# A change to a kernel

A Trainium2 kernel in raw Bass. Each change is traced through the code before it is run; then its result is given, and at the end why.

## The inputs

From the reference program:

~~~python
D_MODEL = 1024
BATCH = 1
SEQ = 256
DEPTH = 1
N_MOD = 6
EPS = 1e-6
GM_CHUNK = 128
GM_HEAD = 128
GM_GROUPS = D_MODEL // GM_HEAD
GM_WIDTH = GM_GROUPS * GM_HEAD
SSM_INNER = 2 * D_MODEL
SSM_HEAD_DIM = 64
SSM_HEADS = SSM_INNER // SSM_HEAD_DIM
SSM_GROUPS = 8
SSM_STATE = 128
SSM_CONV = 4
SSM_CHUNK = 128
CONV_DIM = SSM_INNER + 2 * SSM_GROUPS * SSM_STATE
D_FF = 4 * D_MODEL
IN_SIZES = (GM_WIDTH, GM_WIDTH, SSM_INNER, CONV_DIM, SSM_HEADS, D_MODEL, D_MODEL)
IN_WIDTH = sum(IN_SIZES)
DEPTH_2 = 2
N_MIXERS = 3
D_FF_2 = 2816
LN_EPS = 1e-5
DEEPNORM_ALPHA = (2 * DEPTH_2) ** 0.25
DEEPNORM_BETA = (8 * DEPTH_2) ** -0.25
A_HEADS = 8
A_HEAD_DIM = D_MODEL // A_HEADS
MOBA_BLOCK = 256
MOBA_TOPK = 3
MOBA_Q_CHUNK = 32
REL_BUCKETS = 32
REL_MAX_EXACT = REL_BUCKETS // 2
REL_MAX_DIST = 128
POOL_WINDOWS = (2, 4, 8, 16)
POOL_GROUP = D_MODEL // len(POOL_WINDOWS)
C_HEADS = 4
C_HEAD_DIM = D_MODEL // C_HEADS
C_CONV = 4
C_CHUNK = 64
_drawn_inputs = setup_inputs
def setup_inputs(seed=0):
    out = dict(first_inputs(seed))
    for name, value in second_inputs(seed + 1).items():
        if name != "x":
            out[name + "_2"] = value
    return out
def setup_inputs(seed=0):
    import zlib
    import numpy as np
    out = dict(_drawn_inputs(seed))
    spreads = {}
    factors = {'b_mod': 3.4,
     'gm_norm_w': 22.004,
     'gm_bs': 4.761,
     'conv_b': 8.0,
     'd_skip': 6.682,
     'ssm_norm_w': 6.571,
     'rel_bias_2': 4.799}
    for name, (base, spread) in spreads.items():
        noise = np.random.default_rng([zlib.crc32(name.encode()), seed]).standard_normal(out[name].shape)
        drawn = base * np.exp(spread * noise) if base else spread * noise
        out[name] = jnp.asarray(drawn.astype(out[name].dtype))
    for name, factor in factors.items():
        out[name] = (out[name] * factor).astype(out[name].dtype)
    return out
~~~

## The kernel

This version passes the check below. Parts that the changes do not touch are left out, as marked.

~~~python
import concourse.bass as bass
from concourse import mybir
from contextlib import ExitStack
F32 = mybir.dt.float32
F32R = mybir.dt.float32r
ACT = mybir.ActivationFunctionType
ALU = mybir.AluOpType
AX = mybir.AxisListType
P = 128
T = 256
TT = T // P
D = 1024
# ... lines 13 to 27 left out
SSM_GROUPS = 8
# ... lines 29 to 115 left out
PAIRS = 2 * SSM_GROUPS
# ... lines 117 to 131 left out
def two_blocks(nc, panels, x_in, c_in, cols_in, heads_in, ws_in, bs_in, wdt_in, rel_in, onehot_in, inv_in,
               skew, cum_rows, out):
    ctx = ExitStack()
    with ctx:
# ... lines 136 to 141 left out
        XS = sb("XS", [P, KD, 2, T])
# ... lines 143 to 167 left out
        v_nat = sb("v_nat", [P, KD, TT, P], F32, sgu)
# ... lines 169 to 191 left out
        dtv = sb("dtv", [P, 5, TT, 32], F32, phase)
# ... lines 193 to 213 left out
        v_tok = sb("v_tok", [P, TT, D], F32, attn)
# ... lines 215 to 229 left out
        banks = ctx.enter_context(nc.psum_tensor("banks", [P, 2 * BANKS, CHUNK], F32))
# ... lines 231 to 242 left out
        S = {n: sem(n) for n in (
# ... lines 244 to 248 left out
            "wdt_hi wdt_lo dt_raw dt_y dt_exp dt_one dt_ln dt_ea dt_a bs_clear bs_rounded bs_split y_log cum_done cum_got cum_copied cum_stored decay_gaps "
# ... lines 250 to 331 left out
        def run(eng, s, split, take_up):
            kb, n, kind = STAGES[s][1:4]
            if kb == 8:
                def body(g, u, turn):
# ... lines 336 to 339 left out
                    elif last:
# ... lines 341 to 364 left out
        def _(sp):
# ... lines 366 to 372 left out
            for q in range(RAW, len(PLAN) + RAW):
# ... lines 374 to 376 left out
                elif name == "mod":
# ... lines 378 to 396 left out
        def _(pool):
# ... lines 398 to 415 left out
            pool.wait_ge(S["bs_clear"], 1)
            pool.dma_start(bs[0:1, :], bs_in).then_inc(S["ws_loaded"], 16)
            pool.dma_start(bs[32:33, :], bs_in).then_inc(S["ws_loaded"], 16)
            pool.wait_ge(S["rev_copied"], HEADS // 2)
            pool.wait_ge(S["rev_other"], HEADS // 2)
            pool.dma_start(skew.rearrange("q (h t) -> q h t", t=BIAS_COLS), rev[:, :, :]).then_inc(S["rev_stored"], 16)
            pool.wait_ge(S["ws_loaded"], 48)
            pool.affine_select(out=ws[:, :, :], in_=ws[:, :, :], compare_op=ALU.is_ge, fill=0.0, base=0,
                               pattern=[[0, KD], [1, P]], channel_multiplier=-1).then_inc(S["ws_masked"], 1)
            pool.tensor_copy(ones_r[:, :], ones[0:33, :]).then_inc(S["bs_rounded"], 1)
            pool.tensor_copy(bs_r[:, :], bs[:, :]).then_inc(S["bs_rounded"], 1)
            pool.wait_ge(S["bs_rounded"], 2)
            pool.tensor_tensor(bs_r[32:33, :], bs[32:33, :], bs_r[32:33, :], ALU.subtract).then_inc(S["bs_split"], 1)
            pool.wait_ge(S["bs_split"], 1)
            pool.wait_ge(S["squares"], 2 * KD)
            pool.tensor_tensor(sq[:, 0:4, :], sq[:, 0:4, :], sq[:, 4:8, :], ALU.add).then_inc(S["v_folded"], 1)
            pool.wait_ge(S["v_folded"], 1)
            pool.tensor_tensor(sq[:, 0:2, :], sq[:, 0:2, :], sq[:, 2:4, :], ALU.add).then_inc(S["v_folded"], 1)
            def gating(m):
                pool.wait_ge(S["y_skip"], m + 1)
                pool.tensor_tensor(xbc[:, m, :], xbc[:, m, :], z_t[:, m, :], ALU.mult).then_inc(S["y_gated"], 1)
                pool.wait_ge(S["y_gated"], m + 1)
                if m >= 4:
                    pool.wait_ge(S["y_sums"], m // 2 - 1)
                pool.tensor_tensor(sq[:, m % 4, :], xbc[:, m, :], xbc[:, m, :], ALU.mult).then_inc(S["y_sq"], 1)
            def squares_added(g):
                at = 2 * (g % 2)
                pool.wait_ge(S["y_sq"], 2 * (g + 1))
                pool.tensor_tensor(sq[:, at, :], sq[:, at, :], sq[:, at + 1, :], ALU.add).then_inc(S["y_added"], 1)
            def y_lo(g):
                two = slice(2 * g, 2 * g + 2)
                pool.wait_ge(S["y_hi"], g + 1)
                pool.tensor_tensor(YB[:, two, 1, :], xbc[:, two, :], YB[:, two, 0, :], ALU.subtract)\
                    .then_inc(S["y_lo"], 1)
            def rows_in(n):
                pair = cum_rows[2 * n:2 * n + 2, :].rearrange("(o h) t -> o (h t)", o=1)
                pool.dma_start(rows[:, n % ROW_SLOTS, :], pair.to_broadcast([P, 6 * P])).then_inc(rows_landed[n % ROW_SLOTS], 16)
            pool.wait_ge(S["cum_copied"], 1)
            pool.dma_start(cum_rows, cum_row[:, :]).then_inc(S["cum_stored"], 16)
            pool.wait_ge(S["cum_stored"], 16)
            for n in range(ROW_SLOTS):
                rows_in(n)
            pool.wait_ge(S["mod_turned"], len(MOD_ORDER))
            pool.memset(causal, 1.0).then_inc(S["causal_clear"], 1)
            pool.wait_ge(S["causal_clear"], 1)
            diagonal = causal.rearrange("p (a i) -> p a i", i=P)[:, 0:3:2, :]
# ... lines 462 to 474 stand in the diff
            squares_added(SSM_GROUPS - 2)
            gating(PAIRS - 1)
            y_lo(3)
            squares_added(SSM_GROUPS - 1)
            for g in range(4, SSM_GROUPS):
                y_lo(g)
            pool.wait_ge(half_used, 2 * FIRST_PANEL[INDEX["out"]])
            row = HEADS * BIAS_COLS - 1
            skewed = skew.rearrange("q n -> (q n)")[P - 1:P - 1 + P * row].rearrange("(q n) -> q n", n=row)
            for h in range(HEADS):
                pool.dma_start(near[:, h, :], skewed[:, h * BIAS_COLS:h * BIAS_COLS + T]).then_inc(S["near_loaded"], 16)
            def add_first_group(n):
                k = n - 2
                done = BANKS * SUMMED_AHEAD.index(NORMED[k])
                pool.wait_ge(taken, FIRST_GROUP[INDEX[NORMED[k]]] + 1)
                pool.wait_ge(S["squares"], KD * n + BANKS)
                pool.wait_ge(S["stat_sums"], n)
                total = part[:, :, :]
                for b in range(1, 5):
                    if b > 1:
                        pool.wait_ge(S["norm_part"], done + b - 1)
                    if b >= BANKS:
                        pool.wait_ge(S["squares"], KD * n + b + 1)
                    pool.tensor_tensor(total, XS[:, 0, :, :] if b == 1 else total, XS[:, b, :, :], ALU.add)\
                        .then_inc(S["norm_part"], 1)
            pool.wait_ge(half_used, 2 * FIRST_PANEL[INDEX["ff1"]])
            pool.dma_start(inv[:, :, :], inv_in).then_inc(S["inv_loaded"], 16)
            add_first_group(3)
            for i in range(6):
                if NORMED[i + 2] in SUMMED_AHEAD:
                    add_first_group(4 + i)
                if NORMED[i + 2] == "down2":
                    pool.wait_ge(half_used, 2 * FIRST_PANEL[INDEX["pool_in"]])
                    pool.memset(pu[:, :, 0:PAD], 0.0).then_inc(S["pads_clear"], 1)
                    pool.memset(pw[:, :, 0:PAD], 0.0).then_inc(S["pads_clear"], 1)
                if i < 5:
                    pool.wait_ge(S["norm_lo"], KD * (4 + i))
                for m in range(KD if i < 5 else 0):
                    at = COLS["ln_b"] + KD * i + m
                    pool.tensor_scalar(xb[:, m, :], xb[:, m, :], cols[:, at:at + 1], None, ALU.add)\
                        .then_inc(S["norm_x"], 1)
        @block.tensor
        def _(pe):
            def products(group_u, q, panel_slot, operand, k, starts, stops, chunks=range(4), ready=None, rounded=None, each=None,
                         blocks=range(BANKS)):
                def product(b, c):
                    acc = banks[:, BANKS * group_u + b, 0:T]
                    at = c * CHUNK + b * P
                    kk = k + c - chunks[0]
# ... lines 524 to 543 left out
                if each is not None:
                    pe.wait_ge(panel_lo, 2 * q + 1)
                    for b in blocks:
                        for c in range(4):
# ... lines 548 to 552 left out
                            elif c == 3:
# ... lines 554 to 726 left out
            def dt_projection():
                pe.wait_ge(S["wdt_lo"], 1)
                for t in range(TT):
# ... lines 730 to 742 left out
            def v_turned(j):
# ... lines 744 to 746 left out
                for m in (2 * j, 2 * j + 1):
                    for t in range(TT):
                        last = pe.transpose(banks[:, 5 + j % 3, (m % 2 * TT + t) * P:(m % 2 * TT + t + 1) * P],
# ... lines 750 to 752 left out
            def v_mixed(j):
# ... lines 754 to 757 left out
                whole = banks[:, MIX_BANK[j], :].rearrange("p (m t i) -> p m t i", m=2, t=TT)
                biases = bs_r[:, 2 * j * P:(2 * j + 2) * P].rearrange("q (m i) -> q m i", m=2)
                pe.matmul(whole, ones_r[:, :], biases.unsqueeze(2).to_broadcast([33, 2, TT, P]), start=True, stop=False)
                for m in (2 * j, 2 * j + 1):
                    for t in range(TT):
# ... lines 763 to 765 left out
            def running_sums():
                a_v = dtv[:, 3, :, :]
                pe.wait_ge(S["dt_a"], 1)
                pe.wait_ge(S["sgu_y"], 4)
                pe.matmul(banks[:, 5, 0:32], tri[:, :], a_v[:, 0, :], start=True, stop=True)
                pe.matmul(banks[:, 5, 32:64], ones[:, :], a_v[:, 0, :], start=True, stop=False)
                pe.matmul(banks[:, 5, 32:64], tri[:, :], a_v[:, 1, :], start=False, stop=True)
                pe.matmul(banks[0:32, 6, 0:P], a_v[:, 0, :], tri[:, :], start=True, stop=True)
                second = banks[0:32, 6, P:3 * P].rearrange("q (a i) -> q a i", a=2)
                pe.matmul(second, a_v[:, 0, :], ones[:, :].unsqueeze(1).to_broadcast([P, 2, P]), start=True, stop=False)
                pe.matmul(second, a_v[:, 1, :], tri[:, :].unsqueeze(1).to_broadcast([P, 2, P]),
# ... lines 777 to 817 left out
                    running_sums()
            B = xbc[:, 16:24, :]
            C = xbc[:, 24:32, :]
            def scores_and_tokens(g):
                if g:
                    pe.wait_ge(S["cb_copied"], g)
                pe.matmul(banks[:, 6, 0:T], B[:, g, 0:P], C[:, g, :], start=True, stop=True)
                pe.matmul(banks[:, 6, T:3 * P], B[:, g, P:T], C[:, g, P:T], start=True, stop=True)\
                    .then_inc(S["cb_done"], 1)
                if g:
                    pe.wait_ge(S["xdt_done"], 2 * g)
                for t in range(TT):
                    for m in range(2):
                        last = pe.transpose(banks[:, 4, (2 * t + m) * P:(2 * t + m + 1) * P],
                                            xbc[:, 2 * g + m, t * P:t * P + P], ident[:, :])
                last.then_inc(S["xt_done"], 1)
            def head_outputs(n):
                g = n // 2
                pe.wait_ge(S["m_done"], n + 1)
                pe.wait_ge(S["xdt_done"], 2 * (g + 1))
                if n >= 2:
                    pe.wait_ge(S["y_skip"], n - 1)
                m_of = decay(n)
                for r in range(2):
                    to = banks[HP * r:HP * r + HP, output_bank(n), 0:T]
                    cut = slice((n % 2 * 2 + r) * HP, (n % 2 * 2 + r + 1) * HP)
                    pe.matmul(to, xdt(g, 0)[:, cut], m_of[:, r * 3 * P:r * 3 * P + T], start=True, stop=False)
                    last = pe.matmul(to[:, P:T], xdt(g, 1)[:, cut], m_of[:, r * 3 * P + T:(r + 1) * 3 * P],
                                     start=False, stop=True)
                last.then_inc(S["y_done"], 1)
            def group_sums(g):
                pe.wait_ge(S["y_added"], g + 1)
                if g:
                    pe.wait_ge(S["y_var"], g)
                pe.matmul(banks[:, 3, 0:T], gmean_w[:, :], sq[:, 2 * (g % 2), :], start=True, stop=True)\
                    .then_inc(S["y_sums"], 1)
            pe.wait_ge(S["cum_copied"], 1)
            pe.wait_ge(S["cum_got"], 1)
            pe.wait_ge(S["mod_taken"], 12)
            pe.wait_ge(S["silu_done"], SSM_GROUPS - 1)
            for n in range(PAIRS):
                if n == 8:
                    pe.wait_ge(S["silu_done"], SSM_GROUPS)
                if n % 2 == 0:
                    scores_and_tokens(n // 2)
                for q, half in fill_halves(n):
# ... lines 864 to 871 stand in the diff
                if n == 1:
                    pe.wait_ge(S["y_skip"], PAIRS - 1)
# ... lines 874 to 881 stand in the diff
            stats(2, False, "out")
            busy_border("out")
            stage_k8("ff1", H, norm_block(1), hi_block(1))
            stage_long("ff2", HH, 32, operand_of("ff1", 4))
            stats(3, False, "ff2")
            busy_border("ff2")
            norm = [4]
            def feed_forward(i):
                stage_k8(f"gu{i}", H, norm_block(norm[0] - 2), hi_block(norm[0] - 2))
                stage_long(f"down{i}", HH, 22, operand_of(f"gu{i}", 2))
                stats(norm[0], True, f"down{i}")
                if i < 3:
                    busy_border(f"down{i}")
                norm[0] += 1
            feed_forward(0)
            stage_k8("qk", H, norm_block(norm[0] - 2), hi_block(norm[0] - 2))
            def value_half(g, p, half):
                q = FIRST_PANEL[INDEX["vals"]] + 2 * g + p
                pe.wait_ge(panel_lo, 2 * q + half + 1)
                if p == 0 and half == 0:
                    pe.wait_ge(taken, FIRST_GROUP[INDEX["att_out"]] - 1 + g)
                for t in range(TT):
                    to, tokens = banks[:, value_bank(g, t), :], slice(t * P, t * P + P)
                    for c in (2 * half, 2 * half + 1):
                        k, w = 4 * p + c, slice(c * CHUNK, c * CHUNK + CHUNK)
                        pe.matmul(to, H[:, k, 0, tokens], w_lo[:, q % SPLIT, w], start=k == 0, stop=False)
                        pe.matmul(to, H[:, k, 1, tokens], w_hi[:, q % SPLIT, w], start=False, stop=False)
                        last = pe.matmul(to, H[:, k, 0, tokens], w_hi[:, q % SPLIT, w], start=False, stop=k == KD - 1)
                last.then_inc(half_used, 1)
            def out_half(g, p, half):
                q = FIRST_PANEL[INDEX["att_out"]] + 2 * p + g
                pe.wait_ge(panel_lo, 2 * q + half + 1)
                for b in range(BANKS):
                    acc = banks[:, FAR + b, 0:T] if g else banks[:, NEAR + b // 2, b % 2 * T:b % 2 * T + T]
                    for c in (2 * half, 2 * half + 1):
                        k, at = 4 * p + c, c * CHUNK + b * P
                        if b == 0:
                            pe.wait_ge(S["o_lo"], k + 1)
                        pe.matmul(acc, w_lo[:, q % SPLIT, at:at + P], AO[:, k, 0, :],
                                  start=k == 0 and (g == 1 or b % 2 == 0), stop=False)
                        pe.matmul(acc, w_hi[:, q % SPLIT, at:at + P], AO[:, k, 1, :], start=False, stop=False)
                        last = pe.matmul(acc, w_hi[:, q % SPLIT, at:at + P], AO[:, k, 0, :], start=False,
                                         stop=k == KD - 1 and (g == 1 or b % 2 == 1))
                last.then_inc(half_used, 1)
            def att_scores(h):
                if h == 0:
# ... lines 928 to 1001 left out
        def _(act):
# ... lines 1003 to 1147 left out
            def logs_and_roots():
# ... lines 1149 to 1151 left out
                act.activation(dtv[:, 0, :, :], dtv[:, 0, :, :], ACT.Exp).then_inc(S["dt_exp"], 1)
# ... lines 1153 to 1156 left out
            def dt_log():
                act.wait_ge(S["dt_one"], 1)
                act.activation(dtv[:, 0, :, :], dtv[:, 0, :, :], ACT.Ln).then_inc(S["dt_ln"], 1)
# ... lines 1160 to 1183 left out
                    conv_silu(owed)
                    owed = None
                if ends and name == "v":
                    v_squares(g, 0)
                    v_squares(g, 1)
                if ends and name == "xbc":
                    owed = GROUP_ORDER["xbc"].index(g)
                if after == ("u", 1, 1):
                    logs_and_roots()
                if after == ("z", 0, 0):
                    dt_log()
                if after == ("z", 1, 0):
                    sgu_rounded(0)
                    sgu_rounded(1)
                if after == ("z", 1, 1):
                    sgu_rounded(2)
                    sgu_rounded(3)
            conv_silu(owed)
            def decay_gaps(n):
                act.wait_ge(rows_landed[n % ROW_SLOTS], 16 * (n // ROW_SLOTS) + 16)
                for r in range(2):
                    h = 2 * n + r
                    for t, (at, size) in enumerate(((0, T), (T, P))):
                        gaps = rows[:, n % ROW_SLOTS, 3 * P * r + at:3 * P * r + at + size]
                        act.activation(gaps, gaps, ACT.Relu, bias=dtv[:, 4, t, h:h + 1], scale=-1.0)\
                            .then_inc(S["decay_gaps"], 1)
            def decays(n):
                act.wait_ge(S["decay_gaps"], 4 * (n + 1))
                if n < 2:
                    act.wait_ge(S["silu_done"], SSM_GROUPS - 1 + n)
                if n >= 2:
                    act.wait_ge(S["y_done"], n - 1)
                act.activation(decay(n), rows[:, n % ROW_SLOTS, :], ACT.Exp, scale=-1.0).then_inc(S["exp_done"], 1)
            def y_roots(first, count):
                act.wait_ge(S["y_var"], first + count)
                at = first % 4
                if first == 0:
                    act.preload_act_table_set("natural_log_exp_and_others")
                act.activation(st[:, at:at + count, :], st[:, at:at + count, :], ACT.Ln).then_inc(S["y_log"], count)
                act.wait_ge(S["y_log"], first + count)
                act.activation(st[:, at:at + count, :], st[:, at:at + count, :], ACT.Exp, scale=-0.5)\
                    .then_inc(S["y_root"], count)
            def y_hi(g):
                act.wait_ge(S["y_f"], 2 * (g + 1))
                act.activation(YB[:, 2 * g:2 * g + 2, 0, :], xbc[:, 2 * g:2 * g + 2, :], ACT.Copy).then_inc(S["y_hi"], 1)
            act.wait_ge(S["sgu_lo"], 4)
# ... lines 1230 to 1237 stand in the diff
                    name, g, p = DENSE[q]
                    if p == 1 and half == 1 and name in ("gate_a", "gate_b"):
                        for h in range(2):
                            evict(gate_a if name == "gate_a" else gate_b, ACT.Tanh, name, g, h, 0.5)
                if n == 11:
                    y_roots(0, 4)
                if n >= 13:
                    y_hi(n - 13)
            y_hi(3)
            y_roots(4, 2)
            for q in range(AT["branch_ssm", 0, 0], len(DENSE)):
                name, g, p = DENSE[q]
                n = q - AT["branch_ssm", 0, 0]
                for half in range(2):
                    split_half(q + SPLIT, half)
                for half in range(2):
                    if p == 3:
                        view = MX[:, BANKS * g + 2 * half:BANKS * g + 2 * half + 2, 0, :]
                        act.wait_ge(S["mix_sum"], 2 * g + half + 1)
                        act.activation(view, ev8[:, BANKS * g + 2 * half:BANKS * g + 2 * half + 2, :], ACT.Copy, scale=0.5)\
                            .then_inc(operand_hi, 1)
                if n in (2, 3):
                    y_roots(4 + n, 1)
                if n in HIDDEN_BEHIND:
                    y_hi(4 + HIDDEN_BEHIND.index(n))
            stage("out", squares_post)
            border_root(2, False, "out")
            norm_rounded(1, ev8, mod[:, 24:32], "out")
            stage("ff1", relu2_post)
            stage("ff2", squares_post)
            border_root(3, False, "ff2")
            norm_rounded(2, xb, None, "ff2")
            norms = [3]
            def layer_norm(stage_name, last=False):
                border_root(norms[0] + 1, True, stage_name)
                at = COLS["ln_b"] + KD * (norms[0] - 3)
                if not last:
                    norm_rounded(norms[0], xb, cols[:, at:at + KD], stage_name)
                else:
                    for m in range(KD):
                        act.wait_ge(S["norm_y"], KD * norms[0] + m + 1)
                        act.activation(xb[:, m, :], xb[:, m, :], ACT.Identity, bias=cols[:, at + m:at + m + 1])\
                            .then_inc(S["norm_x"], 1)
                norms[0] += 1
            def feed_forward(i, last=False):
                load_table(ACT.Silu)
# ... lines 1284 to 1303 left out
            for i in range(14):
# ... lines 1305 to 1308 left out
                if i in (3, 7):
                    for t in range(TT):
# ... lines 1311 to 1372 left out
        def _(vec):
# ... lines 1374 to 1417 left out
            def glu_post(s, g, G):
                vec.wait_ge(activated, before("activated", s) + g + 1)
                vec.scalar_tensor_tensor(ev[:, G, 0:2, :], ev[:, G, 0:2, :], 0.5,
                                         banks[:, BANKS * G + 2:BANKS * G + BANKS, 0:T], ALU.mult, ALU.mult)\
                    .then_inc(taken, 1)
                lo_into(HH[:, 0:22, :, :], 2)(s, g, G)
            def relu2_post(s, g, G):
                vec.wait_ge(activated, before("activated", s) + g + 1)
                vec.tensor_tensor(ev[:, G, :, :], group_banks(G), ev[:, G, :, :], ALU.mult).then_inc(taken, 1)
                lo_into(HH[:, :, :, :])(s, g, G)
            def deep_x(m, e):
                return vec.scalar_tensor_tensor(xb[:, m, :], xb[:, m, :], ALPHA, e, ALU.mult, ALU.add)
            def gated_x(col):
                def new_x(m, e):
                    return vec.scalar_tensor_tensor(xb[:, m, :], e, mod[:, col + m:col + m + 1], xb[:, m, :],
                                                    ALU.mult, ALU.add)
# ... lines 1434 to 1480 left out
            def variance(n, mean, eps, stage=None):
# ... lines 1482 to 1489 left out
                elif stage in NORMED:
# ... lines 1491 to 1496 left out
            def apply_norm(k, dest, scale, bias, stage_name, mean=False, operand=True):
                def scaled(m):
                    if mean:
                        vec.wait_ge(S["norm_centred"], KD * (k - 3) + m + 1)
                    vec.scalar_tensor_tensor(dest[:, m, :], xb[:, m, :], scale[:, m:m + 1], st[:, 2, :], ALU.mult,
                                             ALU.mult).then_inc(S["norm_y"], 1)
# ... lines 1503 to 1528 left out
            def mod_sums(j, p):
# ... lines 1530 to 1534 left out
                for c in range(4):
                    weights, by = raw[:, q % RAW, c * CHUNK:c * CHUNK + CHUNK], c_r[:, 4 * p + c, 0:1]
                    if c == 0 and p == 0:
                        step(vec.tensor_scalar(to, weights, by, None, ALU.mult))
                    elif c < 3:
                        step(vec.scalar_tensor_tensor(to, weights, by, to, ALU.mult, ALU.add))
                    else:
                        vec.scalar_tensor_tensor(to, weights, by, to, ALU.mult, ALU.add).then_inc(S["mod_summed"], 1)
# ... lines 1543 to 1552 left out
            def x_scaled(m):
                vec.scalar_tensor_tensor(ev8[:, m, :], xb[:, m, :], mod[:, KD + m:KD + m + 1], st[:, 2, :], ALU.mult,
                                         ALU.mult).then_inc(S["norm_y"], 1)
# ... lines 1556 to 1561 left out
                    if m is not None:
                        x_scaled(m)
                    if m != blocks[0]:
                        x_rest(blocks[-1] if m is None else m - 1)
            vec.memset(tiny[:, :], 1.0).then_inc(S["tiny_set"], 1)
            vec.wait_ge(S["rel_loaded"], 32)
            vec.wait_ge(S["rel_masked"], 1)
            vec.tensor_copy(rel_r[:, 0, :], rel[:, :]).then_inc(S["rel_hi"], 1)
            vec.tensor_copy(onehot_r[:, :], onehot[:, :]).then_inc(S["rel_split"], 1)
            vec.wait_ge(S["rel_hi"], 1)
            vec.tensor_tensor(rel_r[:, 1, :], rel[:, :], rel_r[:, 0, :], ALU.subtract).then_inc(S["rel_split"], 1)
            for h in range(1, HEADS, 2):
                vec.wait_ge(S["rev_done"], h + 1)
                vec.tensor_copy(rev[:, h, :], banks[:, 2, :]).then_inc(S["rev_other"], 1)
            vec.wait_ge(S["squares"], KD)
            step(vec.tensor_tensor(sq[:, 0:4, :], sq[:, 0:4, :], sq[:, 4:8, :], ALU.add))
            vec.tensor_tensor(sq[:, 0:2, :], sq[:, 0:2, :], sq[:, 2:4, :], ALU.add).then_inc(S["x_folded"], 1)
            vec.wait_ge(S["params_loaded"], 16)
            mod_rowed(2)
            variance(0, False, EPS, "x")
            inverse_root(0)
            mod_rowed(0)
            mod_column(2)
            vec.wait_ge(S["mod_taken"], 1)
            x_scaled(0)
            x_scaled(1)
            mod_column(0)
            vec.wait_ge(S["mod_taken"], 2)
            split_half(0, 0)
            x_rest(0)
            x_rest(1)
            split_half(0, 1)
            x_normed(range(2, BANKS))
            split_half(1, 0)
            split_half(1, 1)
            vec.wait_ge(S["wdt_hi"], 1)
            vec.tensor_tensor(wdt_r[:, :, 1, :], wdt[:, :, :], wdt_r[:, :, 0, :], ALU.subtract).then_inc(S["wdt_lo"], 1)
            split_half(2, 0)
            split_half(2, 1)
            mod_rowed(3)
            mod_sums(1, 0)
            mod_sums(1, 1)
            mod_column(3)
            split_half(3, 0)
            mod_column(1)
            vec.wait_ge(S["mod_taken"], 4)
# ... lines 1608 to 1614 stand in the diff
                step(vec.tensor_copy(scratch, raw_dt[:, :, 1, :]))
                step(vec.tensor_tensor(y_v, raw_dt[:, :, 0, :], scratch, ALU.add))
                step(vec.tensor_tensor(y_v, y_v, heads[:, 0, :].unsqueeze(1).to_broadcast([P, TT, 32]), ALU.add))
                vec.scalar_tensor_tensor(scratch, y_v, -1.0, y_v, ALU.mult, ALU.min).then_inc(S["dt_y"], 1)
                vec.wait_ge(S["dt_y"], 1)
                vec.engine_nop().then_inc(S["dt_got"], 1)
            def dt_plus_one():
                vec.wait_ge(S["dt_exp"], 1)
                vec.tensor_scalar(scratch, scratch, 1.0, None, ALU.add).then_inc(S["dt_one"], 1)
            def dt_and_a():
                vec.wait_ge(S["dt_ln"], 1)
                step(vec.scalar_tensor_tensor(dt_v, y_v, 0.0, scratch, ALU.max, ALU.add))
                vec.wait_ge(S["dt_ea"], 1)
                vec.scalar_tensor_tensor(a_v, dt_v, -1.0, ea[:, :].unsqueeze(1).to_broadcast([P, TT, 32]),
# ... lines 1629 to 1635 stand in the diff
                for m in range(KD):
                    at = COLS["gm_norm"] + m
                    vec.scalar_tensor_tensor(v_t[:, m, :], v_t[:, m, :], cols[:, at:at + 1], st[:, 2, :], ALU.mult,
                                             ALU.mult).then_inc(S["sgu_vn"], 1)
            def sgu_gated(j):
                two = slice(2 * j, 2 * j + 2)
                vec.wait_ge(S["sgu_mix"], j + 1)
                mixed = banks[:, (6, 7, 5, 6)[j], :].rearrange("p (m t) -> p m t", m=2)
                vec.tensor_tensor(u_t[:, two, :], mixed, u_t[:, two, :], ALU.mult).then_inc(S["sgu_y"], 1)
            def sgu_rest(j):
                two = slice(2 * j, 2 * j + 2)
                vec.wait_ge(S["sgu_hi"], j + 1)
                vec.tensor_tensor(YA[:, two, 1, :], u_t[:, two, :], YA[:, two, 0, :], ALU.subtract).then_inc(S["sgu_lo"], 1)
            def other_taps(g, h):
                n = GROUP_ORDER["xbc"].index(g)
                bank = PLAN_BANKS["xbc", g][h]
                for tap in range(CONV - 2, -1, -1):
                    back = CONV - 1 - tap
                    if back == 1:
                        vec.wait_ge(S["conv_first"], BANKS * n + 2 * h + 2)
                    else:
                        vec.wait_ge(S["conv_tap"], 2 * (CONV - 2) * n + (CONV - 2) * h + back - 1)
                    for b in (2 * h, 2 * h + 1):
                        w = COLS["conv_w"] + CONV * (BANKS * g + b) + tap
                        last = vec.scalar_tensor_tensor(ev[:, n % 2, b, back:T], banks[:, bank, b % 2 * T:b % 2 * T + T - back],
                                                        cols[:, w:w + 1], ev[:, n % 2, b, back:T], ALU.mult, ALU.add)
                    last.then_inc(S["conv_tap"] if tap else half_taken["xbc"], 1)
            turned = 4
            for q in range(AT["u", 0, 0], FILL):
                name, g, p = DENSE[q]
                after = (name, g, p)
                place = PLAN.index(after)
                if after == ("z", 0, 0):
                    dt_plus_one()
                if after == ("z", 1, 0):
                    sgu_gated(0)
                    sgu_gated(1)
                if after == ("z", 1, 1):
                    sgu_gated(2)
                    sgu_gated(3)
                for half in range(2):
                    split_half(q + SPLIT, half)
                    if name == "xbc" and p == 1:
                        other_taps(g, half)
                    if half == 0 and turned < 12 and PLAN.index(("mod", MOD_ORDER[turned], 1)) < place:
                        mod_column(MOD_ORDER[turned])
# ... lines 1682 to 1701 left out
            def decayed_scores(n):
# ... lines 1703 to 1705 left out
                vec.tensor_tensor(two, two, cb[:, n // 2 % 2, :].unsqueeze(1).to_broadcast([P, 2, 3 * P]),
                                  ALU.mult).then_inc(S["m_done"], 1)
            def causal_scores(g):
# ... lines 1709 to 1711 left out
                vec.tensor_tensor(cb[:, g % 2, :], banks[:, 6, 0:3 * P], causal, ALU.mult).then_inc(S["cb_copied"], 1)
            def tokens_times_dt(g):
# ... lines 1714 to 1716 left out
                for t in range(TT):
                    vec.tensor_tensor(xdt(g, t).rearrange("p (h d) -> p h d", h=4),
                                      banks[:, 4, t * T:t * T + T].rearrange("p (h d) -> p h d", h=4),
                                      dtv[:, 2, t, 4 * g:4 * g + 4].unsqueeze(2).to_broadcast([P, 4, HP]),
                                      ALU.mult).then_inc(S["xdt_done"], 1)
            def skip(m):
                at = COLS["d_skip"] + m
                vec.wait_ge(S["y_done"], m + 1)
                vec.scalar_tensor_tensor(xbc[:, m, :], xbc[:, m, :], cols[:, at:at + 1], banks[:, output_bank(m), 0:T],
                                         ALU.mult, ALU.add).then_inc(S["y_skip"], 1)
            def y_variance(g):
                vec.wait_ge(S["y_sums"], g + 1)
                if g >= 4:
                    vec.wait_ge(S["y_f"], 2 * (g - 3))
                vec.tensor_scalar(st[:, g % 4, :], banks[:, 3, 0:T], EPS, None, ALU.add).then_inc(S["y_var"], 1)
            def y_normed(g):
                vec.wait_ge(S["y_root"], g + 1)
                for m in (2 * g, 2 * g + 1):
                    at = COLS["ssm_norm"] + m
                    vec.scalar_tensor_tensor(xbc[:, m, :], xbc[:, m, :], cols[:, at:at + 1], st[:, g % 4, :],
                                             ALU.mult, ALU.mult).then_inc(S["y_f"], 1)
            def half_banks(stage, g, h):
                return banks[:, PLAN_BANKS[stage, g][h], :].rearrange("p (b t) -> p b t", t=T)
            def bank_ready(stage, g, h, panels):
                if h == 0:
                    vec.wait_ge(first_bank_done, DENSE_ORDER.index((stage, g)) + 1)
                else:
                    vec.wait_ge(half_used, 2 * AT[stage, g, panels - 1] + 2)
            def gate_times(g, h):
                two = slice(BANKS * g + 2 * h, BANKS * g + 2 * h + 2)
                vec.wait_ge(half_taken["gate_a"], taken_count("gate_a", g, h))
                bank_ready("branch_gm", g, h, 2)
                vec.scalar_tensor_tensor(gate_a[:, two, :], gate_a[:, two, :], 1.0, half_banks("branch_gm", g, h),
                                         ALU.add, ALU.mult).then_inc(half_taken["branch_gm"], 1)
            def mixed(g, h):
                two = slice(BANKS * g + 2 * h, BANKS * g + 2 * h + 2)
                vec.wait_ge(half_taken["gate_b"], taken_count("gate_b", g, h))
                bank_ready("branch_ssm", g, h, 4)
                vec.scalar_tensor_tensor(ev8[:, two, :], gate_b[:, two, :], 1.0, half_banks("branch_ssm", g, h),
                                         ALU.add, ALU.mult).then_inc(half_taken["branch_ssm"], 1)
                vec.wait_ge(half_taken["branch_ssm"], 2 * g + h + 1)
                vec.tensor_tensor(ev8[:, two, :], ev8[:, two, :], gate_a[:, two, :], ALU.add).then_inc(S["mix_sum"], 1)
            def mixed_rest(g, h):
                two = slice(BANKS * g + 2 * h, BANKS * g + 2 * h + 2)
                vec.wait_ge(operand_hi, 2 * g + h + 1)
                vec.scalar_tensor_tensor(MX[:, two, 1, :], ev8[:, two, :], 0.5, MX[:, two, 0, :], ALU.mult, ALU.subtract)\
                    .then_inc(operand_lo, 1)
# ... lines 1764 to 1771 stand in the diff
                if n >= 5 and n % 2:
                    y_variance((n - 5) // 2)
                decayed_scores(n)
                for q, half in fill_halves(n):
                    split_half(q + SPLIT, half)
                    name, g, p = DENSE[q]
                    if p == 1 and half == 1 and name == "branch_gm":
                        for h in range(2):
                            gate_times(g, h)
                if n >= 12:
                    y_normed(n - 12)
            skip(PAIRS - 2)
            skip(PAIRS - 1)
            for q in range(AT["branch_ssm", 0, 0], len(DENSE)):
                name, g, p = DENSE[q]
                n = q - AT["branch_ssm", 0, 0]
                if n in (2, 3):
                    y_variance(4 + n)
                for half in range(2):
                    if p == 3:
                        mixed(g, half)
                    else:
                        split_half(q + SPLIT, half)
                if n in HIDDEN_BEHIND:
                    y_normed(4 + HIDDEN_BEHIND.index(n))
                if p == 3:
                    for half in range(2):
                        split_half(q + SPLIT, half)
                        mixed_rest(g, half)
            stage_x("out", gated_x(16))
            variance(2, False, EPS, "out")
            apply_norm(1, ev8, mod[:, 32:40], mod[:, 24:32], "out")
            stage("ff1", relu2_post)
            stage_x("ff2", gated_x(40))
            variance(3, False, EPS, "ff2")
            apply_norm(2, xb, cols[:, COLS["final"]:COLS["final"] + KD], None, "ff2")
            norms = [3]
            def layer_norm(stage_name, i, last=False):
                k = norms[0]
                at = KD * i
                variance(k + 1, True, LN_EPS, stage_name)
                apply_norm(k, xb, cols[:, COLS["ln_g"] + at:COLS["ln_g"] + at + KD],
                           cols[:, COLS["ln_b"] + at:COLS["ln_b"] + at + KD], stage_name, True, not last)
                norms[0] += 1
            def feed_forward(i, ln, last=False):
                stage(f"gu{i}", glu_post)
# ... lines 1818 to 1822 left out
            def biased_scores(h):
# ... lines 1824 to 1827 left out
                vec.scalar_tensor_tensor(pr[:, 0:P], b[:, 0:P], SCALE, near[:, h, P:T], ALU.mult, ALU.add)\
                    .then_inc(S["s_biased"], 1)
                vec.scalar_tensor_tensor(pr[:, P:3 * P], b[:, P:3 * P], SCALE, near[:, h, :], ALU.mult, ALU.add)\
# ... lines 1831 to 1835 left out
                vec.tensor_scalar(sm[:, h, 2:4], sm[:, h, 0:2], -1.0, None, ALU.mult).then_inc(S["s_max"], 1)
            def normed_probs(h):
# ... lines 1838 to 1840 left out
                vec.tensor_scalar(pr[:, 0:P], pr[:, 0:P], sm[:, h, 6:7], None, ALU.mult)
                vec.tensor_scalar(pr[:, P:3 * P], pr[:, P:3 * P], sm[:, h, 7:8], None, ALU.mult).then_inc(S["p_norm"], 1)
# ... lines 1843 to 1876 left out
            def pool_means(*pairs):
                edge = max(WINDOWS)
                vec.wait_ge(S["inv_loaded"], 16)
                for w in pairs:
                    b, sums = slice(2 * w, 2 * w + 2), pw[:, LEVEL[w]:LEVEL[w] + 2, PAD:]
                    mark(vec.tensor_tensor(pooled[:, b, 0:edge], sums[:, :, 0:edge],
                                           inv[:, w, :].unsqueeze(1).to_broadcast([P, 2, edge]), ALU.mult))
                    step(vec.scalar_tensor_tensor(pooled[:, b, edge:T], sums[:, :, edge:T], 1.0 / WINDOWS[w],
                                                  pu[:, b, PAD + edge:], ALU.mult, ALU.subtract))
# ... lines 1886 to 1892 left out
            def pool_scaled(n):
                for b in range(BANKS):
                    at = COLS["pool_scale"] + BANKS * (1 - n) + b
                    vec.wait_ge(S["pool_y_hi"], BANKS * n + b + 1)
                    vec.scalar_tensor_tensor(H[:, BANKS * n + b, 1, :], banks[:, pool_bank(n, b), 0:T], cols[:, at:at + 1],
                                             H[:, BANKS * n + b, 0, :], ALU.mult, ALU.subtract)\
# ... lines 1899 to 1999 left out
~~~

## The check

Each version is built for the chip and then run in the instruction-level simulator with its race detector on. The run must end, and the outputs must be finite and agree with the reference within bounds. A version can fail by a data race, a semaphore race, a deadlock, NaN or inf, wrong values, a read of memory that it has not written, or a refusal by the build. The simulator fills memory that was never written with NaN and refuses most reads of bytes that still belong to an earlier tile. The race detector takes semaphore waits and drains, with what follows from them, as order. Queue order serves between TensorE's matmuls and transposes, except in the row-tile case below; on another engine it does not order a compute instruction's write after an earlier compute instruction's read, whatever the distance. It also counts as data races, when nothing orders them, two engines on one PSUM bank and 32-partition quadrant, reads included; two matmuls from different row tiles of one tiling mode into one bank and quadrant; and two Pool instructions in which different Q7 cores both read or both write the same 16 partitions, the cores being counted from each operand's start partition. A wait on an engine's compute instruction covers its earlier compute instructions. Most reads of SBUF or PSUM bytes last written under another tensor's name are refused, padding included.

## Change 1, to the kernel above

~~~diff
--- before.py
+++ after.py
@@ -462,13 +462,14 @@
             pool.affine_select(out=diagonal, in_=diagonal, compare_op=ALU.is_ge, fill=0.0, base=0,
                                pattern=[[0, 2], [1, P]], channel_multiplier=-1).then_inc(S["causal_set"], 1)
             for n in range(PAIRS):
-                if n >= 2:
+                if n >= 2 and n % 2 == 0:
                     gating(n - 2)
                 if n + ROW_SLOTS < PAIRS:
                     pool.wait_ge(S["exp_done"], n + 1)
                     rows_in(n + ROW_SLOTS)
-                if n >= 4 and n % 2 == 0:
-                    squares_added((n - 4) // 2)
+                if n >= 2 and n % 2:
+                    gating(n - 2)
+                    squares_added((n - 3) // 2)
                 if n >= 13:
                     y_lo(n - 13)
             gating(PAIRS - 2)
@@ -864,8 +865,9 @@
                     plan_half(q, half, YA if DENSE[q][0] == "branch_gm" else H)
                 if n % 2 == 0 and n >= 4:
                     group_sums((n - 4) // 2)
-                if n:
+                if n % 2:
                     head_outputs(n - 1)
+                    head_outputs(n)
             for q in range(AT["branch_ssm", 0, 0], len(DENSE)):
                 p = DENSE[q][2]
                 n = q - AT["branch_ssm", 0, 0]
@@ -874,8 +876,6 @@
                 for half in range(2):
                     pe.wait_ge(S["y_lo"], 2 * p + half + 1)
                     plan_half(q, half, YB)
-                    if n == 0 and half == 0:
-                        head_outputs(PAIRS - 1)
                 if 1 <= n < 3:
                     group_sums(SSM_GROUPS - 3 + n)
             stage_k8("out", MX, lambda k: pe.wait_ge(operand_lo, -(-k // 2)))
@@ -1230,8 +1230,11 @@
             act.wait_ge(S["cum_got"], 1)
             decay_gaps(0)
             for n in range(PAIRS):
-                decays(n)
-                if n + 1 < PAIRS:
+                if n % 2 == 0:
+                    decays(n)
+                    decay_gaps(n + 1)
+                    decays(n + 1)
+                elif n + 1 < PAIRS:
                     decay_gaps(n + 1)
                 for q, half in fill_halves(n):
                     split_half(q + SPLIT, half)
@@ -1608,7 +1611,7 @@
             x_normed(range(BANKS, BANKS + 2))
             split_half(3, 1)
             x_normed(range(BANKS + 2, KD))
-            scratch, y_v, dt_v, a_v, ncum = (dtv[:, n, :, :] for n in range(5))
+            scratch, y_v, dt_v, a_v, run_sum = (dtv[:, n, :, :] for n in range(5))
             def dt_argument():
                 vec.wait_ge(S["dt_raw"], 1)
                 raw_dt = banks[:, 7, 0:P].rearrange("p (t a h) -> p t a h", t=TT, a=2)
@@ -1629,7 +1632,7 @@
                                          ALU.mult, ALU.mult).then_inc(S["dt_a"], 1)
             def running_sums():
                 vec.wait_ge(S["cum_done"], 1)
-                vec.tensor_scalar(ncum, banks[:, 5, 0:64].rearrange("p (t h) -> p t h", t=TT), 1.0, None, ALU.mult)\
+                vec.tensor_scalar(run_sum, banks[:, 5, 0:64].rearrange("p (t h) -> p t h", t=TT), 1.0, None, ALU.mult)\
                     .then_inc(S["cum_got"], 1)
             def v_normed():
                 vec.wait_ge(S["stat_root"], 2)
@@ -1764,8 +1767,9 @@
             vec.wait_ge(S["cum_got"], 1)
             vec.wait_ge(S["causal_set"], 1)
             for n in range(PAIRS):
-                if n >= 2:
+                if n >= 2 and n % 2 == 0:
                     skip(n - 2)
+                    skip(n - 1)
                 if n % 2 == 0:
                     causal_scores(n // 2)
                     tokens_times_dt(n // 2)
~~~

### Trace

1. The hunks in order.
- Pool pair loop: `gating(n - 2)` stays before `rows_in` at even n and moves after it at odd n. `squares_added` moves from even n, with `(n - 4) // 2`, to odd n, with `(n - 3) // 2`. Touched: `sq` slots, `xbc`, `y_gated`, `y_sq`, `y_added`.
- TensorE loop: at odd n, heads n-1 and n are issued together. Touched: `output_bank`, `y_done`.
- TensorE `branch_ssm` loop: the deferred `head_outputs(PAIRS - 1)` is removed.
- ScalarE loop: at even n, `decays(n)`, `decay_gaps(n + 1)`, `decays(n + 1)`; at odd n, only the next gaps.
- VectorE: `ncum` becomes `run_sum` (two hunks), the same view `dtv[:, 4]`.
- VectorE loop: at even n, `skip(n - 2)` and `skip(n - 1)`.

2. Pool trips, with PAIRS = 16 and SSM_GROUPS = 8. n=2: gating(0). n=3: gating(1), squares_added(0). n=4: gating(2). n=5: gating(3), squares_added(1). n=13: gating(11), squares_added(5), y_lo(0). n=14: gating(12), y_lo(1). n=15: gating(13), squares_added((15-3)//2 = 6), y_lo(2). The loop therefore covers groups 0 to 6. The removed form ended at n=14 with (14-4)//2 = 5.

3. What follows the loop? The hunk ends on `gating(PAIRS - 2)`. The unchanged next lines are `squares_added(SSM_GROUPS - 2)`, `gating(PAIRS - 1)`, `y_lo(3)`, `squares_added(SSM_GROUPS - 1)`. The first of these is squares_added(6) again. Group 6 is folded twice, and `y_added` reaches 9 instead of 8.

4. Does the second fold change data? For g=6, `at = 2 * (g % 2)` is 0. The instruction is `pool.tensor_tensor(sq[:, at, :], sq[:, at, :], sq[:, at + 1, :], ALU.add)`. After n=15, sq[0] holds s12 + s13 and sq[1] holds s13. gating(14), in between, writes sq[14 % 4 = 2], so sq[1] is still s13. The second fold leaves sq[0] = s12 + 2·s13.

5. Do the two folds race with each other? The Trainium skill warns that consecutive Pool instructions are no barrier by themselves. Between the folds, gating(14) issues its `xbc` product and executes `pool.wait_ge(S["y_gated"], m + 1)` with 15. That product comes after the first fold in Pool's order, and a wait on an engine's compute instruction covers its earlier compute ones. The folds are ordered.

6. Does the second fold race with TensorE's read of sq[0]? group_sums(6) waits `y_added` >= 7, which the first fold alone satisfies. However, it is called at n=1 of the `branch_ssm` loop, after both halves have waited `S["y_lo"], 2 * p + half + 1`. With panels in the order p = 0, 1, 2, 3 (the plan itself is left out), p=1 and the last wait is y_lo >= 4. That is y_lo(3), issued on Pool after the second fold. The read is thus ordered after it and sees s12 + 2·s13 on every schedule.

7. Does the extra count release group 7 early? group_sums(7) waits `y_added` >= 8, which the duplicate now satisfies before squares_added(7) runs. At its place, n=2, TensorE has waited y_lo >= 6 for p=2. y_lo(4) and y_lo(5) stand after `squares_added(SSM_GROUPS - 1)` on Pool. That wait restores the order, so group 7 is complete when read.

8. Other `sq` reuse. gating(4) waits y_sums >= 1 before overwriting sq[0]; gating(12) waits 5, gating(14) waits 6. These cover groups 0, 4 and 5. The duplicate touches only slots 0 and 1, last summed by group_sums(4). No overwrite is early.

9. Could Pool and TensorE deadlock? TensorE at n=4 needs y_added 1, from Pool n=3. Pool there needs y_skip 2, from VectorE n=2, which needs y_done 2, from TensorE n=1. At n=14, y_added 6 comes from Pool n=13, which needs y_skip 12, from VectorE n=12, and that needs TensorE n=11. gating(14) needs y_sums 6, from TensorE n=14. Each dependency reaches an earlier place; no cycle.

10. Heads, trip by trip. TensorE n=1 issues heads 0 and 1, needing m_done 1 and 2. VectorE supplies these in trips 0 and 1, and ScalarE runs decays(0) and decays(1) in its trip 0. At n=3, heads 2 and 3 need y_skip 1 and 2, both from VectorE n=2. At n=15, heads 14 and 15 need y_skip 13 and 14, both from VectorE n=14, and m_done 16 from VectorE n=15. The removed late head 15 is replaced by this one, so y_done still reaches 16 and the final skip(14) and skip(15) are met. The definition of `output_bank` is left out; the wait for the skip two heads earlier still precedes each head.

11. ScalarE waits. decay_gaps(1) needs slot row 1, loaded before the loop when ROW_SLOTS is at least 2. decays(n+1) at even n waits y_done >= n, from TensorE n-1, one trip earlier. For n=2 that is y_done 2 from TensorE n=1. For n=14 it is 14 from TensorE n=13. The gaps are complete because `act.wait_ge(S["decay_gaps"], 4 * (n + 1))` stands before each exponential. `rows_in(n + ROW_SLOTS)` still waits exp_done n+1, so no row slot is overwritten while read.

12. VectorE. At n=2, skip(0) and skip(1) precede causal_scores(1); TensorE issues the scores of group 1 at its n=2 after heads 0 and 1. Waiting for both heads strengthens the protection of `xdt` and `cb`. The opening waits of `causal_scores` and `tokens_times_dt` are left out. The rename writes the same bytes with the same `* 1.0`; ScalarE reads them as `dtv[:, 4, ...]`, and no printed line still uses `ncum`.

13. How far does the doubled term reach? `gmean_w` turns sq[0] into the mean of group 6; y_variance(6) adds EPS and y_roots forms exp(-0.5·ln). With heads of similar size, the mean square is about 1.5 times too large and the root about 0.82 of its value. y_normed(6) applies it to `xbc` blocks 12 and 13, which feed `YB` and `branch_ssm`. One eighth of the normalised branch is about 18 percent low. Everything stays positive and finite. The inputs enlarge `ssm_norm_w` by 6.571, so the branch is not negligible.

14. Weighing. The regrouped heads, decays and skips keep their orders and find their counts. The certain fault is the second squares_added(6): ordered on both sides by the y_gated and y_lo waits, it should produce no race report, only a wrong variance for group 6. A race is the lesser possibility, should the unseen panel order differ. The forecast is a complete run with finite outputs that disagree with the reference.

Verdict before the run: it gives wrong values (chance of passing: 4 in 100).

### Result

The version failed with a data race.

~~~text
RaceCondition: Single-core race (core 0)
READ(XS) without proper synchronization with prior op WRITE(XS) which is Pool instruction #87, but this READ is only synchronized with Pool instructions through #83.
Prior Instruction I-445 :  PL TensorTensor wait:S[y_sq]>=14 out=[dt.float32@XS_set+256:[[4096, 128], [1, 256]]] in=[dt.float32@XS_set+256:[[4096, 128], [1, 256]], dt.float32@XS_set+768:[[4096, 128], [1, 256]]] op=AluOpType.add  update:S[y_added]++1
Current Instruction I-3356 :  PE Matmult wait:S[y_var]>=6 out=[dt.float32@banks_set+1536:[[4096, 128], [1, 256]]] in=[dt.float32@XS_set+256:[[4096, 128], [1, 256]], dt.float32@gmean_w_set:[[128, 128], [1, 128]]] start_tensor_calc=True stop_tensor_calc=True tile_size=(128, 128) tile_position=(0, 0)  update:S[y_sums]++1
~~~

## Trying a fix

Step 3 found the duplicate squares_added(6). Prior I-445, waiting y_sq>=14, is its second fold, Pool #87. Current I-3356 is group_sums(6), waiting y_var>=6. Its y_added>=7 reaches only the first fold, #83, four instructions earlier; step 6's assumed y_lo ordering is absent.

~~~diff
--- before.py
+++ after.py
@@ -474,5 +474,4 @@
                     y_lo(n - 13)
             gating(PAIRS - 2)
-            squares_added(SSM_GROUPS - 2)
             gating(PAIRS - 1)
             y_lo(3)
~~~

With the later call removed, group 6 is folded once at n=15, after gating(13), and y_added ends at 8. Then y_added>=7 covers the only fold of group 6, and >=8 means group 7. The sq reuse waits still name earlier groups, and no new wait or space arises. The remaining risk is in the left-out definition of `output_bank` and the left-out waits for xdt and cb under the paired heads; it looks small. Chance of passing: 88 in 100.

The patched version passed the check.

The run bears out the cause: with the single line `squares_added(SSM_GROUPS - 2)` after the loop gone, the check passes (not run on a chip). The patch cures the fault and gives up nothing of the change. Limiting the fold inside the loop to n < 15 would be another place. The pass covers the regrouped hunks together, so none is proven alone. It does not show the left-out waits that the forecast names.

## Why change 1 failed

By the check's terms and the message, a semaphore count covers only instructions up to the one that reaches it. Before the change group 6 had one fold, the one after `gating(PAIRS - 2)`, so the count of 7 in `group_sums(6)` could come from nothing else.

A chip would be exposed too. The Trainium skill's architecture page calls unsynced concurrent access to one memory a real hazard. TensorE may read the slot mid-write, or after it as s12 + 2·s13; a read that comes first gets the right sum (not run).

The trace in hindsight. Steps 3 to 5 found the duplicate fold; step 6 went wrong. It assumed "panels in the order p = 0, 1, 2, 3", so that p=1 at n=1 and y_lo >= 4 ordered the read.

Printed code refutes that order. VectorE reaches `y_variance(4 + n)` for group 7 at n=3, and `y_normed(7)` can come only after it, at the end of that trip or later. If n=3 were p=3, `mixed(g, half)` would stand before `y_normed(7)`, waiting for a panel whose TensorE halves need y_lo 8, hence `y_normed(7)`: a deadlock in the passing kernel. The likely order repeats p=0 at n=1, where only y_lo 2 has been awaited; that fits "through #83".

Step 7 fails with it. At n=2 with p=1, y_lo 4 is `y_lo(3)`, which stands before `squares_added(SSM_GROUPS - 1)`, so the early y_added 8 likely frees group 7 too soon (not run). The patched version lacks this. Step 8's "No overwrite is early" is false as well: it takes `group_sums(4)` as the last read of slot 0, but the duplicate's own write there is not ordered against the read of `group_sums(6)`. Step 14 repeats the error of step 6 in "ordered on both sides", and so expected no race report and ranked wrong values first.

To carry over. When a fold moves to another loop trip, compare the loop's last index with the calls after the loop: a repeated call adds a write that the reader's count may not cover, and shifts every later count of its semaphore. Before a panel order is used to close the race, test it against the waits of the passing kernel.
